# A change to a kernel

A Trainium2 kernel in Tile. Each change is traced through the code before it is run; then its result is given, and at the end why.

## The inputs

From the reference program:

~~~python
D_MODEL = 2048
BATCH = 1
SEQ = 512
DEPTH = 1
MIX_WIDTH = D_MODEL
CONV_CH = MIX_WIDTH // 2
CONV_GROUPS = 8
CONV_K = 31
GDN_HEAD_DIM = 128
GDN_V_HEADS = (MIX_WIDTH // 2) // GDN_HEAD_DIM
GDN_QK_HEADS = GDN_V_HEADS // 2
GDN_K_WIDTH = GDN_QK_HEADS * GDN_HEAD_DIM
GDN_V_WIDTH = GDN_V_HEADS * GDN_HEAD_DIM
SHORT_CONV_K = 4
CHUNK = 64
D_FF = ((8 * D_MODEL // 3 + 255) // 256) * 256
FFN_CONV_K = 3
EPS = 1e-6
IN_WIDTH = 2 * CONV_CH + 2 * GDN_K_WIDTH + 2 * GDN_V_WIDTH + 2 * GDN_V_HEADS
kernel_name = "hymba_style_conformer_conv_gated_deltanet_convffn"
_drawn_inputs = setup_inputs
def setup_inputs(seed: int = 0) -> dict:
    key = jax.random.key(seed)
    ks = jax.random.split(key, 24)
    L = DEPTH
    def nrm(k, shape, scale):
        return jax.random.normal(k, shape, jnp.float32) * scale
    dt = jnp.exp(jax.random.uniform(ks[10], (L, GDN_V_HEADS), jnp.float32,
                                    np.log(1e-3).astype(np.float32), np.log(1e-1).astype(np.float32)))
    return {
        "x": nrm(ks[0], (BATCH, SEQ, D_MODEL), 1.0),
        "mix_norm_g": 1.0 + nrm(ks[1], (L, D_MODEL), 0.02),
        "w_in": nrm(ks[2], (L, D_MODEL, IN_WIDTH), D_MODEL ** -0.5),
        "conv_dw_w": nrm(ks[3], (L, CONV_K, CONV_CH), CONV_K ** -0.5),
        "conv_dw_b": nrm(ks[4], (L, CONV_CH), 0.02),
        "conv_ln_g": 1.0 + nrm(ks[5], (L, CONV_CH), 0.02),
        "conv_ln_b": nrm(ks[6], (L, CONV_CH), 0.02),
        "conv_pw_w": nrm(ks[7], (L, CONV_CH, CONV_CH), CONV_CH ** -0.5),
        "conv_pw_b": nrm(ks[8], (L, CONV_CH), 0.02),
        "gdn_conv_w": nrm(ks[9], (L, SHORT_CONV_K, 2 * GDN_K_WIDTH + GDN_V_WIDTH), SHORT_CONV_K ** -0.5),
        "gdn_a_log": jnp.log(jax.random.uniform(ks[11], (L, GDN_V_HEADS), jnp.float32, 1.0, 16.0)),
        "gdn_dt_bias": dt + jnp.log(-jnp.expm1(-dt)),
        "gdn_norm_g": 1.0 + nrm(ks[12], (L, GDN_HEAD_DIM), 0.02),
        "w_out": nrm(ks[13], (L, MIX_WIDTH, D_MODEL), MIX_WIDTH ** -0.5),
        "ffn_norm_g": 1.0 + nrm(ks[14], (L, D_MODEL), 0.02),
        "w_up": nrm(ks[15], (L, D_MODEL, 2 * D_FF), D_MODEL ** -0.5),
        "ffn_conv_w": nrm(ks[16], (L, FFN_CONV_K, D_FF), FFN_CONV_K ** -0.5),
        "ffn_conv_b": nrm(ks[17], (L, D_FF), 0.02),
        "w_down": nrm(ks[18], (L, D_FF, D_MODEL), D_FF ** -0.5),
        "final_norm_g": 1.0 + nrm(ks[19], (D_MODEL,), 0.02),
    }
def setup_inputs(seed=0):
    import zlib
    import numpy as np
    out = dict(_drawn_inputs(seed))
    spreads = {}
    factors = {'mix_norm_g': 3.407,
     'conv_dw_b': 19.443,
     'conv_ln_g': 44.416,
     'conv_ln_b': 52.816,
     'conv_pw_b': 35.264,
     'gdn_norm_g': 7.378,
     'ffn_norm_g': 11.71,
     'ffn_conv_b': 16.857,
     'final_norm_g': 8.491}
    for name, (base, spread) in spreads.items():
        noise = np.random.default_rng([zlib.crc32(name.encode()), seed]).standard_normal(out[name].shape)
        drawn = base * np.exp(spread * noise) if base else spread * noise
        out[name] = __import__('jax').numpy.asarray(drawn.astype(out[name].dtype))
    for name, factor in factors.items():
        out[name] = (out[name] * factor).astype(out[name].dtype)
    return out
~~~

## The kernel

This version passes the check below. Parts that the changes do not touch are left out, as marked.

~~~python
import heapq
from collections import deque
from contextlib import ExitStack
import numpy as np
import concourse.bacc as _bacc
import concourse.bass as bass
import concourse.tile as tile
from concourse import mybir
from concourse._compat import with_exitstack
from concourse.bass_utils import run_bass_kernel_spmd
F32 = mybir.dt.float32
F32R = mybir.dt.float32r
AF = mybir.ActivationFunctionType
ALU = mybir.AluOpType
AX = mybir.AxisListType
P = 128
T = 512
NB = 4
D = 2048
KT = D // P
CH = 1024
NC = CH // P
NH = 8
NG = 4
DFF = 5632
NF = DFF // P
CHUNKS = 4
FC = NF // CHUNKS
EPS = 1e-6
TAPS = 31
ORDER = [
    ("a", 0), ("a", 1), ("g", 0), ("a", 2), ("g", 1), ("a", 3), ("g", 2), ("a", 4), ("g", 3),
    ("a", 5), ("a", 6), ("a", 7),
] + [("z", h) for h in range(NH)]
H2_LEFT = 22
TAP_PRIORITY = -600
COLS = [
    ("mix_g", KT), ("ffn_g", KT), ("fin_g", KT),
    ("dw_w", NC * TAPS), ("dw_b", NC), ("ln_g", NC), ("ln_b", NC), ("pw_b", NC),
    ("qkv_w", 16 * 4), ("norm_g", 1), ("fc_w", NF * 3), ("fc_b", NF),
    ("a_log", NH), ("dt_bias", NH),
]
OFF = {}
NP_ = 0
# ... lines 45 to 47 left out
CONSTS = [("ident", P), ("upper", P), ("strict", P), ("ones", P), ("m32", 64), ("sel", 16)]
COFF = {}
NCST = 0
for _n, _c in CONSTS:
    COFF[_n] = NCST
    NCST += _c
class Event:
    def __init__(self):
        self.done = False
        self.waiters = []
class Flow:
    LEAD = 1.2
    def __init__(self, nc):
        self.nc = nc
        self.pe = 0.0
        self.dve = 0.0
        self.heap = []
        self.seq = 0
        self.jobs = deque()
    def spawn(self, gen, delay=0.0, event=None):
        ev = event or Event()
        self._push(self.pe + delay, gen, ev)
        return ev
    def _push(self, t, gen, ev):
        heapq.heappush(self.heap, (t, self.seq, gen, ev))
        self.seq += 1
    def finish(self, ev):
        ev.done = True
        for w in ev.waiters:
            w[0] -= 1
            if w[0] == 0:
                self._push(self.pe + w[3], w[1], w[2])
    def run(self):
        while self.heap and self.heap[0][0] <= self.pe:
            _, _, gen, ev = heapq.heappop(self.heap)
            try:
                r = next(gen)
            except StopIteration:
                self.finish(ev)
                continue
            if isinstance(r, (int, float)):
                self._push(self.pe + r, gen, ev)
            else:
                events, after = r
                left = [e for e in events if not e.done]
                if not left:
                    self._push(self.pe + after, gen, ev)
                else:
                    w = [len(left), gen, ev, after]
                    for e in left:
                        e.waiters.append(w)
    def pump(self):
        self.dve = max(self.dve, self.pe)
        while self.jobs and self.dve < self.pe + self.LEAD:
            if next(self.jobs[0], None) is None:
                self.jobs.popleft()
    def tick(self):
        self.run()
        self.pump()
    def drain(self, events):
        while not all(e.done for e in events):
            self.pe = max(self.pe + 0.5, self.heap[0][0] if self.heap else 0.0) if not self.jobs else self.pe + 0.5
            self.tick()
    def settle(self, n):
        while len(self.jobs) > n:
            self.pe += 0.5
            self.tick()
    def matmul(self, out, lhsT, rhs, start=True, stop=True):
        n = int(np.prod(rhs.shape[1:]))
        self.pe += max(n * (1 if rhs.dtype == F32R else 4) / 2400.0, 0.025) + 0.0025
        self.nc.tensor.matmul(out, lhsT=lhsT, rhs=rhs, start=start, stop=stop)
    def transpose(self, out, in_, identity):
        self.pe += 4 * identity.shape[1] / 2400.0 + 0.0025
        self.nc.tensor.transpose(out=out, in_=in_, identity=identity)
    def __getattr__(self, name):
        f = getattr(self.nc.vector, name)
        def call(*args, **kw):
            out = kw["out"] if "out" in kw else args[0]
            self.dve = max(self.dve, self.pe) + (int(np.prod(out.shape[1:])) + 66) / 960.0 + 0.06
            return f(*args, **kw)
        return call
@with_exitstack
def tile_trunk(ctx: ExitStack, tc: tile.TileContext, xT, w_k, w_ba, w_m, pw, w_out, w_up, w_down, par_d, cst_d, out):
    nc = tc.nc
    fl = Flow(nc)
    V = fl
    ctx.enter_context(tc.manual_schedule(engines={mybir.EngineType.PE}))
    cpool = ctx.enter_context(tc.tile_pool(name="const", bufs=1))
    wpool = ctx.enter_context(tc.tile_pool(name="wts", bufs=1))
    apool = ctx.enter_context(tc.tile_pool(name="acts", bufs=1))
    cctx, gctx = ExitStack(), ExitStack()
    bpool = cctx.enter_context(tc.tile_pool(name="conf", bufs=1, side="right"))
    gpool = gctx.enter_context(tc.tile_pool(name="gdn", bufs=1))
    acc_ps = ctx.enter_context(tc.tile_pool(name="acc_ps", bufs=1, space=bass.MemoryType.PSUM))
    misc_ps = ctx.enter_context(tc.tile_pool(name="misc_ps", bufs=1, space=bass.MemoryType.PSUM))
    dram = ctx.enter_context(tc.tile_pool(name="scratch", bufs=1, space=bass.MemoryType.DRAM))
    uid = [0]
    def nm(s):
        uid[0] += 1
        return f"{s}_{uid[0]}"
    def A(name, dt=F32R):
        return apool.tile([P, T], dt, tag="a", bufs=32, name=nm(name))
    G_BUFS = {"kk": 8, "cv": 4, "qs": 2, "vb": 4, "qkd": 3, "qkm": 1, "o": 2, "oT": 1, "nL": 2}
    C_BUFS = {"u": 5, "ca": 2, "cf": 3, "y": 1}
    def B(tag, name, dt=F32, shape=(P, T)):
        if tag in C_BUFS:
            return bpool.tile(list(shape), dt, tag=tag, bufs=C_BUFS[tag], name=nm(name))
        return gpool.tile(list(shape), dt, tag=tag, bufs=G_BUFS[tag], name=nm(name))
    def DE(name, shape):
        return gpool.tile(list(shape), F32, tag="DE", bufs=4, name=nm(name))
    def acc(name="acc"):
        return acc_ps.tile([P, T], F32, tag="acc", bufs=4, name=nm(name))
    def misc(name="misc"):
        return misc_ps.tile([P, T], F32, tag="misc", bufs=4, name=nm(name))
    def sm(name, cols, bufs=2, rows=P, pool=None):
        return (pool or gpool).tile([rows, cols], F32, tag=name, bufs=bufs, name=nm(name))
    par = cpool.tile([P, NP_], F32, name="par")
    cst = cpool.tile([P, NCST], F32, name="cst")
    nc.scalar.dma_start(par[:, 0:KT], par_d[:, 0:KT])
    nc.gpsimd.dma_start(cst, cst_d)
    nc.gpsimd.dma_start(par[:, KT:], par_d[:, KT:])
    def pc(n, i=0, w=1):
        return par[:, OFF[n] + i : OFF[n] + i + w]
    def cc(n, w):
        return cst[:, COFF[n] : COFF[n] + w]
# ... lines 173 to 178 left out
    mhalf = cpool.tile([P, 32], F32, name="mhalf")
    nc.gpsimd.memset(mhalf, -0.5)
    def b4(ap):
        return ap.unsqueeze(1).to_broadcast([P, NB, P])
    def b4s(ap):
        return ap.unsqueeze(2).to_broadcast([P, NB, P])
    def v4(ap):
        return ap.rearrange("p (b c) -> p b c", b=NB)
    def blk(b):
        return slice(b * P, (b + 1) * P)
    def rsqrt_pow(src, cols, name, pool=None):
        r = sm(name, cols, bufs=4, pool=pool)
        nc.gpsimd.tensor_tensor(out=r, in0=src, in1=mhalf[:, 0:cols], op=ALU.pow)
        return r
    def split_w(src, n, piece=512, first=False):
        raw = wpool.tile([P, 1024], F32, tag="raw", bufs=3, name=nm("wraw"))
        out_ = []
        with tc.high_priority(offset=4000):
            if first:
                for o in range(0, n, piece):
                    nc.sync.dma_start(raw[:, o : o + piece], src[:, o : o + piece])
            else:
                nc.sync.dma_start(raw[:, :n], src)
            for o in range(0, n, piece):
                w = min(piece, n - o)
                hi = wpool.tile([P, 512], F32R, tag="hi", bufs=4, name=nm("whi"))
                lo = wpool.tile([P, 512], F32R, tag="lo", bufs=4, name=nm("wlo"))
                nc.scalar.copy(out=hi[:, :w], in_=raw[:, o : o + w])
                V.tensor_tensor(out=lo[:, :w], in0=raw[:, o : o + w], in1=hi[:, :w].bitcast(F32), op=ALU.subtract)
                out_.append((hi, lo))
        return out_
    def mm3(ps, whi, wlo, xhi, xlo, first, last):
        fl.matmul(ps, lhsT=whi, rhs=xhi, start=first, stop=False)
        fl.matmul(ps, lhsT=whi, rhs=xlo, start=False, stop=False)
        fl.matmul(ps, lhsT=wlo, rhs=xhi, start=False, stop=last)
        fl.tick()
    def mtile(src, xs):
        ps = acc()
        n = len(xs)
        for k0 in range(0, n, 8):
            kk = min(8, n - k0)
            parts = split_w(src[:, k0 * P : (k0 + kk) * P], kk * P)
            for j in range(kk):
                hi, lo = parts[j // 4]
                sl = blk(j % 4)
                k = k0 + j
                mm3(ps, hi[:, sl], lo[:, sl], xs[k][0], xs[k][1], k == 0, k == n - 1)
        return ps
    def split_scaled(src, g, name, alloc):
        hi = alloc(name + "h", F32R)
        lo = alloc(name + "l", F32R)
        nc.scalar.activation(out=hi, in_=src, func=AF.Copy, scale=g)
        V.scalar_tensor_tensor(out=lo, in0=src, scalar=g, in1=hi.bitcast(F32), op0=ALU.mult, op1=ALU.subtract)
        return hi, lo
    def split_plain(src, name):
        hi = A(name + "h")
        lo = A(name + "l")
        nc.scalar.copy(out=hi, in_=src)
        V.tensor_tensor(out=lo, in0=src, in1=hi.bitcast(F32), op=ALU.subtract)
        return hi, lo
    def add_square(src, total, alloc):
        if total is None:
            total = alloc("sqsum")
            nc.scalar.activation(out=total, in_=src, func=AF.Square)
        else:
            sq = alloc("sq")
            nc.scalar.activation(out=sq, in_=src, func=AF.Square)
            V.tensor_tensor(out=total, in0=total, in1=sq, op=ALU.add)
        return total
    def rms_stats(total, bcast, alloc):
        ps = misc("stat")
        for b in range(NB):
            fl.matmul(ps[:, b : b + 1], lhsT=total[:, blk(b)], rhs=ones[:, 0:1])
        ms = sm("ms", NB, pool=cpool)
        V.tensor_scalar(out=ms, in0=ps[:, 0:NB], scalar1=1.0 / D, scalar2=EPS, op0=ALU.mult, op1=ALU.add)
        r = rsqrt_pow(ms, NB, "rstd", cpool)
        dg = alloc("diag")
        for b in range(NB):
            V.tensor_scalar_mul(dg[:, blk(b)], ident, r[:, b : b + 1])
        yield 3.0
        ps2 = misc("statb")
        fl.matmul(ps2, lhsT=ones, rhs=dg)
        nc.scalar.copy(out=bcast, in_=ps2)
        return r
    def rstd_tile(name):
        return cpool.tile([P, T], F32, tag="rstdb", bufs=1, name=name)
    rstd_bc = rstd_tile("rstd1_bc")
    scr_n = dram.tile([NH * NB, P, P], F32, name="scr_n")
    scr_d = dram.tile([NH, P, T], F32, name="scr_d")
    scr_y = dram.tile([NC, P, T], F32, name="scr_y")
    scr_o = dram.tile([NH, P, T], F32, name="scr_o")
    scr_t = dram.tile([P, 32, 32], F32, name="scr_t")
    scr_e = dram.tile([P, 32, 32], F32, name="scr_e")
    def nrows(h):
        return scr_n[h * NB : (h + 1) * NB].rearrange("b i j -> i b j")
    xg = []
    total = None
    k_ps = [acc() for _ in range(3)]
    ba_ps = misc("ba")
    baw = B("cv", "baw")
    bah = [DE("bah", (P, 8, P)) for _ in range(2)]
    xtmp = lambda name: B("kk" if name == "x" else "vb", name)
    nc.gpsimd.dma_start(baw[:, 0 : KT * 16], w_ba)
    nc.gpsimd.memset(baw[:, KT * 16 :], 0.0)
    zpad = baw[:, KT * 16 : KT * 16 + 96].unsqueeze(1).to_broadcast([P, 8, 96])
    for i in range(2):
        src = baw[:, i * 128 : (i + 1) * 128].rearrange("p (k c) -> p k c", k=8)
        nc.scalar.copy(out=bah[i][:, :, 0:16].bitcast(F32R), in_=src)
        V.tensor_tensor(out=bah[i][:, :, 16:32].bitcast(F32R), in0=src, in1=bah[i][:, :, 0:16], op=ALU.subtract)
        V.tensor_copy(bah[i][:, :, 32:P].bitcast(F32R), zpad)
    parts = []
    for k in range(KT):
        xs = xtmp("x")
        with tc.high_priority(offset=4000):
            nc.sync.dma_start(xs, xT[k])
        if k % 2 == 0:
            parts = split_w(w_k[:, k * 384 : (k + 2) * 384], 768, piece=384, first=k == 0)
        hi, lo = split_scaled(xs, pc("mix_g", k), "xg", A)
        if total is None:
            total = B("cf", "sqsum")
            nc.scalar.activation(out=total, in_=xs, func=AF.Square)
        else:
            add_square(xs, total, xtmp)
        xg.append((hi, lo))
        whi, wlo = parts[k % 2]
        for m in range(3):
            mm3(k_ps[m], whi[:, blk(m)], wlo[:, blk(m)], hi, lo, k == 0, k == KT - 1)
        bw = bah[k // 8][:, k % 8, :].bitcast(F32R)
        fl.matmul(ba_ps, lhsT=bw, rhs=hi, start=k == 0, stop=False)
        fl.matmul(ba_ps, lhsT=bw, rhs=lo, start=False, stop=k == KT - 1)
    gt = {n: gpool.tile([P, w], F32, name=n) for n, w in (
        ("beta", 32), ("nbeta", 32), ("graw", 32), ("ea", NH), ("eg", 96), ("nbeg", 32), ("baT", 64))}
    beta, nbeta, graw, ea, eg, nbeg = [gt[n] for n in ("beta", "nbeta", "graw", "ea", "eg", "nbeg")]
    baT = gt["baT"].rearrange("p (c b) -> p c b", b=NB)
    stat_ev, g_ev = Event(), Event()
    def first_stats():
        ba_sb = B("cv", "ba_sb")
        nc.scalar.copy(out=ba_sb[0:32, :], in_=ba_ps[0:32, :])
        rstd = yield from rms_stats(total, rstd_bc, lambda n: B("cf", n))
        fl.finish(stat_ev)
        bt = misc("bt")
        for b in range(NB):
            fl.matmul(bt[:, b * 16 : (b + 1) * 16], lhsT=ba_sb[0:32, blk(b)], rhs=sel)
        V.tensor_tensor(
            out=baT, in0=bt[:, 0:64].rearrange("p (b c) -> p c b", b=NB),
            in1=rstd.unsqueeze(1).to_broadcast([P, 16, NB]), op=ALU.mult)
        bF = gt["baT"]
        nc.scalar.activation(out=beta, in_=bF[:, 0:32], func=AF.Sigmoid)
        V.tensor_scalar_mul(nbeta, beta, -1.0)
        sp = [sm(f"sp{i}", 32, 1) for i in range(6)]
        ay = sp[0]
        V.tensor_tensor(
            out=ay.rearrange("p (h b) -> p h b", h=NH), in0=baT[:, 8:16, :],
            in1=pc("dt_bias", 0, NH).unsqueeze(2).to_broadcast([P, NH, NB]), op=ALU.add)
        V.scalar_tensor_tensor(out=sp[1], in0=ay, scalar=-1.0, in1=ay, op0=ALU.mult, op1=ALU.min)
        nc.scalar.activation(out=sp[1], in_=sp[1], func=AF.Exp)
        nc.scalar.activation(out=ea, in_=pc("a_log", 0, NH), func=AF.Exp)
        V.tensor_scalar_add(sp[2], sp[1], 2.0)
        V.reciprocal(sp[2], sp[2])
        V.tensor_tensor(out=sp[2], in0=sp[1], in1=sp[2], op=ALU.mult)
        V.tensor_tensor(out=sp[3], in0=sp[2], in1=sp[2], op=ALU.mult)
        V.tensor_scalar_mul(sp[4], sp[3], 1.0 / 17.0)
        for n in (15, 13, 11, 9, 7, 5, 3):
            V.scalar_tensor_tensor(out=sp[4], in0=sp[4], scalar=1.0 / n, in1=sp[3], op0=ALU.add, op1=ALU.mult)
        V.scalar_tensor_tensor(out=sp[4], in0=sp[4], scalar=1.0, in1=sp[2], op0=ALU.add, op1=ALU.mult)
        V.tensor_scalar_max(sp[5], ay, 0.0)
        V.scalar_tensor_tensor(out=sp[5], in0=sp[4], scalar=2.0, in1=sp[5], op0=ALU.mult, op1=ALU.add)
        V.scalar_tensor_tensor(
            out=graw.rearrange("p (h b) -> p h b", h=NH), in0=sp[5].rearrange("p (h b) -> p h b", h=NH), scalar=-1.0,
            in1=ea.unsqueeze(2).to_broadcast([P, NH, NB]), op0=ALU.mult, op1=ALU.mult)
        fl.finish(g_ev)
        yield 8.0
        gps = misc("gps")
        fl.matmul(gps[:, 0:32], lhsT=upper, rhs=graw)
        fl.matmul(gps[:, 32:64], lhsT=strict, rhs=graw)
        fl.matmul(gps[:, 64:96], lhsT=ones, rhs=graw)
        nc.scalar.activation(out=eg, in_=gps[:, 0:96], func=AF.Exp)
        V.tensor_tensor(out=nbeg, in0=nbeta, in1=eg[:, 0:32], op=ALU.mult)
    def conv_silu(ps, ti, name, tag="cv"):
        raw = B("cv", name + "r")
        V.tensor_tensor(out=raw, in0=ps, in1=rstd_bc, op=ALU.mult)
        a = B("cv", name + "a")
        nc.scalar.activation(out=a, in_=raw, func=AF.Copy, scale=pc("qkv_w", ti * 4 + 3))
        for s in (1, 2, 3):
            V.scalar_tensor_tensor(
                out=a[:, s:], in0=raw[:, : T - s], scalar=pc("qkv_w", ti * 4 + 3 - s), in1=a[:, s:],
                op0=ALU.mult, op1=ALU.add)
        r = B(tag, name + "s")
        nc.scalar.activation(out=r, in_=a, func=AF.Silu)
        return r
    def square(t, name):
        sq = B("cv", name)
        nc.scalar.activation(out=sq, in_=t, func=AF.Square)
        return sq
    def inv_norm(sq, mul, name):
        ps = misc("l2")
        for b in range(NB):
            fl.matmul(ps[:, b : b + 1], lhsT=sq[:, blk(b)], rhs=ones[:, 0:1])
        a = sm("l2a", NB)
        V.tensor_scalar(out=a, in0=ps[:, 0:NB], scalar1=EPS, scalar2=mul, op0=ALU.add, op1=ALU.mult)
        return rsqrt_pow(a, NB, name)
    def transpose4(src):
        ps = misc("tr")
        for b in range(NB):
            fl.transpose(out=ps[:, blk(b)], in_=src[:, blk(b)], identity=ident)
        return ps
    kT, ktok = [None] * NG, [None] * NG
    ls, ti_ = DE("ls", (P, 32, 32)), DE("ti", (P, 32, 32))
    def k_chain(g, ps, prev):
        yield [stat_ev], 1.0
        ks = conv_silu(ps, 4 + g, "k")
        sq = square(ks, "l2sq")
        yield [g_ev], 9.0 + 3.0 * g
        slg = []
        for h in (2 * g, 2 * g + 1):
            t = B("vb", "slg")
            nc.gpsimd.tensor_tensor(out=v4(t), in0=b4(strict), in1=b4s(graw[:, h * NB : (h + 1) * NB]), op=ALU.mult)
            slg.append(t)
        rk = inv_norm(sq, 1.0, "rk")
        tp = transpose4(ks)
        kt = B("kk", "ktok")
        V.tensor_tensor(out=v4(kt), in0=v4(tp), in1=b4s(rk), op=ALU.mult)
        yield 3.5
        tp2 = transpose4(kt)
        kTg = B("kk", "kT")
        nc.scalar.copy(out=kTg, in_=tp2)
        yield prev[:-1], 1.5
        kk = misc("kk")
        for b in range(NB):
            fl.matmul(kk[:, blk(b)], lhsT=kTg[:, blk(b)], rhs=kTg[:, blk(b)])
        kkm = B("qkm", "kkm")
        V.tensor_tensor(out=v4(kkm), in0=v4(kk), in1=b4(strict), op=ALU.mult)
        decs = []
        for i in range(2):
            h = 2 * g + i
            dp = misc("dec")
            fl.matmul(dp, lhsT=upper, rhs=slg[i])
            dec = B(("qkd", "o")[g % 2], "dec")
            nc.scalar.activation(out=dec, in_=dp, func=AF.Exp)
            nl = B(("nL", "qs")[g % 2], "nL")
            for b in range(NB):
                V.scalar_tensor_tensor(
                    out=nl[:, blk(b)], in0=kkm[:, blk(b)], scalar=nbeta[:, h * NB + b : h * NB + b + 1],
                    in1=dec[:, blk(b)], op0=ALU.mult, op1=ALU.mult)
            nc.gpsimd.dma_start(nrows(h), v4(nl))
            decs.append(dec)
        for d in range(4):
            dd = slice(d * 32, (d + 1) * 32)
            nc.gpsimd.dma_start(ls[d * 32 + g * 8 : d * 32 + g * 8 + 8], scr_n[g * 8 : (g + 1) * 8, dd, dd])
        kT[g], ktok[g] = kTg, kt
        yield 2.5
        for i in range(2):
            tp3 = transpose4(decs[i])
            nc.scalar.copy(out=decs[i], in_=tp3)
            nc.scalar.dma_start(scr_d[2 * g + i], decs[i])
    def inversion(chains):
        nc.gpsimd.memset(ti_, 0.0)
        nc.gpsimd.memset(ti_.rearrange("p i j -> p (i j)")[:, 0 : 1024 : 33], 1.0)
        yield chains, 3.0
        tmp = B("qkm", "invt")
        for j in range(31):
            n, w = 31 - j, j + 1
            tv = tmp[:, 0 : n * w].rearrange("p (a b) -> p a b", b=w)
            V.tensor_tensor(
                out=tv, in0=ls[:, j + 1 :, j : j + 1].to_broadcast([P, n, w]),
                in1=ti_[:, j : j + 1, 0:w].to_broadcast([P, n, w]), op=ALU.mult)
            V.tensor_tensor(out=ti_[:, j + 1 :, 0:w], in0=ti_[:, j + 1 :, 0:w], in1=tv, op=ALU.add)
            if j % 4 == 3:
                yield 2.0
        nc.gpsimd.dma_start(scr_t, ti_)
        nc.scalar.copy(out=ls, in_=ti_.rearrange("p i j -> p j i"))
        nc.scalar.dma_start(scr_e, ls)
    def inverses(g, before, E, evs):
        yield before, 0.0
        DEg = []
        for scr in (scr_t, scr_e):
            t = DE("DEm", (P, 8, P))
            nc.gpsimd.memset(t, 0.0)
            for d in range(4):
                dd = slice(d * 32, (d + 1) * 32)
                nc.gpsimd.dma_start(
                    t[dd, :, dd], scr[d * 32 + g * 8 : d * 32 + g * 8 + 8].rearrange("b i j -> i b j"))
            DEg.append(t.rearrange("p b c -> p (b c)"))
        for i in range(2):
            fl.spawn(inverse(2 * g + i, DEg, E), 9.0 + 1.0 * i, evs[i])
    def inverse(h, DEg, E):
        Dm, Em = [t[:, h % 2 * T : (h % 2 + 1) * T] for t in DEg]
        nl = B("nL", "nLr")
        nc.gpsimd.dma_start(v4(nl), nrows(h))
        yield 3.0
        bc = v4(Em).rearrange("p b (x y c) -> p b x y c", x=2, y=2)[:, :, :, 1, :]
        q64 = lambda b: slice(b * 64, (b + 1) * 64)
        y = misc("y1")
        for b in range(NB):
            fl.matmul(y[:, q64(b)], lhsT=nl[:, blk(b)], rhs=bc[:, b])
        yt = sm("yt", 256, 1)
        y3 = lambda t: t[:, 0:256].rearrange("p (b c) -> p b c", b=NB)
        V.tensor_tensor(out=y3(yt), in0=y3(y), in1=m32.unsqueeze(1).to_broadcast([P, NB, 64]), op=ALU.mult)
        yield 1.8
        e1 = misc("e1")
        for b in range(NB):
            fl.matmul(e1[:, q64(b)], lhsT=Dm[:, blk(b)], rhs=yt[:, q64(b)])
        V.tensor_tensor(out=bc, in0=bc, in1=e1[:, 0:256].rearrange("p (b x c) -> p b x c", b=NB, x=2), op=ALU.add)
        yield 1.8
        d2p = misc("d2p")
        for b in range(NB):
            fl.transpose(out=d2p[0:64, q64(b)], in_=Em[0:64, b * P : b * P + 64], identity=ident[0:64, 0:64])
        d2 = sm("d2", 256, 1, rows=64)
        nc.scalar.copy(out=d2, in_=d2p[0:64, 0:256])
        y2p = misc("y2p")
        for b in range(NB):
            fl.matmul(y2p[0:64, q64(b)], lhsT=nl[:, b * P : b * P + 64], rhs=Em[:, b * P + 64 : (b + 1) * P])
        y2 = sm("y2", 256, 1, rows=64)
        nc.scalar.copy(out=y2, in_=y2p[0:64, 0:256])
        yield 2.2
        e2 = misc("e2")
        for b in range(NB):
            fl.matmul(e2[0:64, q64(b)], lhsT=d2[:, q64(b)], rhs=y2[:, q64(b)])
        nc.scalar.copy(out=v4(Em)[0:64, :, 64:P], in_=y3(e2)[0:64])
        E[h] = Em
        yield 1.0
    E, vb, qst = {}, {}, {}
    def q_task(g, ps, k_ev):
        qs = conv_silu(ps, g, "q", "qs")
        sq = square(qs, "l2sq")
# ... lines 504 to 509 left out
        V.tensor_tensor(out=v4(qkm), in0=v4(qk), in1=b4(upper), op=ALU.mult)
# ... lines 511 to 521 left out
    def v_task(h, ps):
        vs = conv_silu(ps, 8 + h, "v")
        yield 5.5
        tp = transpose4(vs)
        t = B("vb", "vb")
        V.tensor_tensor(out=v4(t), in0=v4(tp), in1=b4s(beta[:, h * NB : (h + 1) * NB]), op=ALU.mult)
        vb[h] = t
    def scan(g, events):
# ... lines 530 to 596 left out
        for i in range(2):
# ... lines 598 to 600 left out
            nc.scalar.dma_start(scr_o[2 * g + i], t)
            yield 1.5
    ln_ev = [Event() for _ in range(NC)]
    def conformer(c, pgate, pval):
        sg = B("cf", "sg")
        V.tensor_tensor(out=sg, in0=pgate, in1=rstd_bc, op=ALU.mult)
        nc.scalar.activation(out=sg, in_=sg, func=AF.Sigmoid)
        u = B("u", "u")
        V.tensor_tensor(out=u, in0=pval, in1=rstd_bc, op=ALU.mult)
        V.tensor_tensor(out=u, in0=u, in1=sg, op=ALU.mult)
        fl.jobs.append(conv31(c, u))
    def conv31(c, u):
        a = B("ca", "cacc")
        nc.scalar.activation(
            out=a, in_=u, func=AF.Identity, scale=pc("dw_w", c * TAPS + TAPS - 1), bias=pc("dw_b", c))
        for s in range(1, TAPS):
            with tc.high_priority(offset=TAP_PRIORITY):
                V.scalar_tensor_tensor(
                    out=a[:, s:], in0=u[:, : T - s], scalar=pc("dw_w", c * TAPS + TAPS - 1 - s), in1=a[:, s:],
                    op0=ALU.mult, op1=ALU.add)
            yield 1
        fl.spawn(layer_norm(c, a), fl.dve - fl.pe + 2.0, ln_ev[c])
    def layer_norm(c, a):
        tp = transpose4(a)
        bn = sm("bn", NB * 6, 1, pool=bpool)
        mv = sm("mv", NB * 2, pool=bpool)
        for b in range(NB):
            V.bn_stats(out=bn[:, b * 6 : (b + 1) * 6], in_=tp[:, blk(b)])
        for b in range(NB):
            V.bn_aggr(out=mv[:, b * 2 : (b + 1) * 2], in_=bn[:, b * 6 : (b + 1) * 6])
        mv2 = mv.rearrange("p (b c) -> p b c", c=2)
        va = sm("va", NB, pool=bpool)
        V.tensor_scalar_add(va.unsqueeze(2), mv2[:, :, 1:2], EPS)
        rl = rsqrt_pow(va, NB, "rl", bpool)
        nmr = sm("nmr", NB, pool=bpool)
        V.scalar_tensor_tensor(
            out=nmr.unsqueeze(2), in0=mv2[:, :, 0:1], scalar=-1.0, in1=rl.unsqueeze(2), op0=ALU.mult, op1=ALU.mult)
        n = B("cf", "lnn")
        for b in range(NB):
            nc.scalar.activation(
                out=n[:, blk(b)], in_=tp[:, blk(b)], func=AF.Identity, scale=rl[:, b : b + 1], bias=nmr[:, b : b + 1])
        yield 6.0
        tp2 = transpose4(n)
        y = B("y", "y")
        nc.scalar.activation(out=y, in_=tp2, func=AF.Silu, scale=pc("ln_g", c), bias=pc("ln_b", c))
        nc.scalar.dma_start(scr_y[c], y)
    def z_task(h, ps, scan_ev):
        zs = B("kk", "z")
        V.tensor_tensor(out=zs, in0=ps, in1=rstd_bc, op=ALU.mult)
        nc.scalar.activation(out=zs, in_=zs, func=AF.Silu)
        outb[h] = zs
        yield [scan_ev], 0.0
        ot = B("oT", "oTr")
        nc.gpsimd.dma_start(ot, scr_o[h])
        V.tensor_tensor(out=zs, in0=zs, in1=ot, op=ALU.mult)
    wi = [0]
    def in_tile():
        wi[0] += 1
        return mtile(w_m[wi[0] - 1], xg)
    fl.spawn(first_stats(), 1.0)
    chains = []
    for g in range(3):
        chains.append(fl.spawn(k_chain(g, k_ps[g], chains[-2:]), 0.2 * g))
    k3 = in_tile()
    chains.append(fl.spawn(k_chain(3, k3, chains[-2:])))
    inv_ev = fl.spawn(inversion(chains))
    scan_ev, z_ev, outb = {}, [], [None] * NH
    for kind, i in ORDER:
        if kind == "a":
# ... lines 670 to 672 left out
        elif kind == "z":
            z_ev.append(fl.spawn(z_task(i, in_tile(), scan_ev[i // 2])))
        else:
            ee = [Event(), Event()]
            fl.spawn(inverses(i, [inv_ev] + [scan_ev[g] for g in (i - 2,) if g in scan_ev], E, ee))
            evs = ee + [fl.spawn(q_task(i, in_tile(), chains[i]))]
            for h in (2 * i, 2 * i + 1):
                evs.append(fl.spawn(v_task(h, in_tile())))
            scan_ev[i] = fl.spawn(scan(i, evs + [scan_ev[g] for g in (i - 1,) if g in scan_ev]))
    fl.drain(z_ev)
    obhl = [split_plain(o, "ob") for o in outb]
    gctx.close()
    late = ctx.enter_context(tc.tile_pool(name="late", bufs=1, reuse_waits="tile"))
    def L(name, dt=F32, tag="lt", bufs=4):
        return late.tile([P, T], dt, tag=tag, bufs=bufs, name=nm(name))
    yhl = [None] * NC
    def y_task(c):
        yield [ln_ev[c]], 0.0
        y = B("cf", "yr")
        nc.gpsimd.dma_start(y, scr_y[c])
        yhl[c] = split_plain(y, "y")
    y_ev = [fl.spawn(y_task(c)) for c in range(NC)]
    x2 = []
    for m in range(KT):
        t = L("x2", F32, "x2", KT)
        tc.keep_in_program_order(nc.sync.dma_start(t, xT[m]))
        ps = mtile(w_out[m][:, 0:1024], obhl)
        V.tensor_tensor(out=t, in0=t, in1=ps, op=ALU.add)
        x2.append(t)
    fl.drain(y_ev)
    ahl = []
    for m in range(NC):
        ps = mtile(pw[m], yhl)
        hi, lo = A("ah"), A("al")
        nc.scalar.activation(out=hi, in_=ps, func=AF.Identity, bias=pc("pw_b", m))
        V.scalar_tensor_tensor(
            out=lo, in0=ps, scalar=pc("pw_b", m), in1=hi.bitcast(F32), op0=ALU.add, op1=ALU.subtract)
        ahl.append((hi, lo))
    cctx.close()
    late2 = ctx.enter_context(tc.tile_pool(name="late2", bufs=1, side="right", reuse_waits="tile"))
    n2 = [0]
    def H2(name, dt):
        n2[0] += 1
        if n2[0] <= H2_LEFT:
            return L(name, dt, "h2", H2_LEFT)
        return late2.tile([P, T], dt, tag="h2", bufs=2 * KT - H2_LEFT, name=nm(name))
    h2 = []
    total = None
    for m in range(KT):
        ps = mtile(w_out[m][:, 1024:2048], ahl)
        t = x2[m]
        V.tensor_tensor(out=t, in0=t, in1=ps, op=ALU.add)
        h2.append(split_scaled(t, pc("ffn_g", m), "h2", H2))
        total = add_square(t, total, L)
    rstd2 = rstd_tile("rstd2_bc")
    fl.spawn(rms_stats(total, rstd2, L), 3.0)
    def ffn_tile(f):
        ps = mtile(w_up[2 * f], h2)
        raw = A("fg", F32)
        V.tensor_tensor(out=raw, in0=ps, in1=rstd2, op=ALU.mult)
        a = A("fa", F32)
        nc.scalar.activation(out=a, in_=raw, func=AF.Identity, scale=pc("fc_w", f * 3 + 2), bias=pc("fc_b", f))
        for s in (1, 2):
            V.scalar_tensor_tensor(
                out=a[:, s:], in0=raw[:, : T - s], scalar=pc("fc_w", f * 3 + 2 - s), in1=a[:, s:],
                op0=ALU.mult, op1=ALU.add)
        nc.scalar.activation(out=a, in_=a, func=AF.Silu)
        V.tensor_tensor(out=a, in0=a, in1=rstd2, op=ALU.mult)
        ps = mtile(w_up[2 * f + 1], h2)
        V.tensor_tensor(out=a, in0=a, in1=ps, op=ALU.mult)
        return split_plain(a, "act")
    def down(c, acts, total, last):
        for m in range(KT):
            ps = mtile(w_down[c, m], acts)
            V.tensor_tensor(out=x2[m], in0=x2[m], in1=ps, op=ALU.add)
            if last:
                total = add_square(x2[m], total, L)
        return total
    acts = {}
    for f in range(NF):
        acts[f] = ffn_tile(f)
        c = f // FC
        if f % FC == 0 and c > 0:
            down(c - 1, [acts[i] for i in range((c - 1) * FC, c * FC)], None, False)
    total = down(CHUNKS - 1, [acts[i] for i in range((CHUNKS - 1) * FC, NF)], None, True)
    rstd3 = rstd_tile("rstd3_bc")
    fl.drain([fl.spawn(rms_stats(total, rstd3, L))])
    for m in range(KT):
        V.scalar_tensor_tensor(
            out=x2[m], in0=x2[m], scalar=pc("fin_g", m), in1=rstd3, op0=ALU.mult, op1=ALU.mult)
        nc.sync.dma_start(out[m], x2[m])
def _tiles(w, kt):
    k, n = w.shape
    return np.ascontiguousarray(w.reshape(kt, P, n // P, P).transpose(2, 1, 0, 3).reshape(n // P, P, kt * P))
def _constants():
    c = np.zeros((P, NCST), np.float32)
    i = np.arange(P)
    c[:, COFF["ident"] : COFF["ident"] + P] = np.eye(P)
    c[:, COFF["upper"] : COFF["upper"] + P] = i[:, None] <= i[None, :]
    c[:, COFF["strict"] : COFF["strict"] + P] = i[:, None] > i[None, :]
    c[:, COFF["ones"] : COFF["ones"] + P] = 1.0
    n = np.concatenate([np.arange(32, 64), np.arange(96, 128)])
    c[:, COFF["m32"] : COFF["m32"] + 64] = (i[:, None] // 64 == n[None, :] // 64) & (i[:, None] % 64 < 32)
    c[0:32, COFF["sel"] : COFF["sel"] + 16] = np.concatenate([np.eye(16), np.eye(16)])
    return c
def kernel(**inputs):
    a = {k: np.asarray(v) for k, v in inputs.items()}
    def cols(v, n):
        return v.reshape(n, P).T
    xT = np.ascontiguousarray(a["x"][0].T).reshape(KT, P, T)
# ... lines 783 to 785 left out
    k0 = 20
    v0 = 24
    z0 = 32
    w_k = np.ascontiguousarray(
        wt[k0 : k0 + 3].reshape(3, P, KT, P).transpose(1, 2, 0, 3).reshape(P, KT * 384))
# ... lines 791 to 793 left out
    w_m = np.ascontiguousarray(wt[order])
    w_ba = np.ascontiguousarray(w_in[:, 5120:].reshape(KT, P, 16).transpose(1, 0, 2).reshape(P, KT * 16))
    pw = _tiles(a["conv_pw_w"][0], NC)
    w_out = _tiles(np.roll(a["w_out"][0], -CH, axis=0), KT)
    up = _tiles(a["w_up"][0], KT)
    w_up = np.ascontiguousarray(np.stack([up[:NF], up[NF:]], 1).reshape(2 * NF, P, KT * P))
    w_down = np.stack([_tiles(a["w_down"][0][c * FC * P : (c + 1) * FC * P], FC) for c in range(CHUNKS)])
    par = np.empty((P, NP_), np.float32)
    def put(n, v):
        par[:, OFF[n] : OFF[n] + v.shape[1]] = v
# ... lines 804 to 815 left out
    put("a_log", np.tile(a["gdn_a_log"], (P, 1)))
    put("dt_bias", np.tile(a["gdn_dt_bias"], (P, 1)))
# ... lines 818 to 823 left out
    aps = [nc.dram_tensor(k, v.shape, mybir.dt.from_np(v.dtype), kind="ExternalInput").ap() for k, v in arrays.items()]
    o = nc.dram_tensor("out_0_dram", (KT, P, T), F32, kind="ExternalOutput").ap()
# ... lines 826 to 833 left out
~~~

## The check

Each version is built for the chip and then run in the instruction-level simulator with its race detector on. The run must end, and the outputs must be finite and agree with the reference within bounds. A version can fail by a data race, a semaphore race, a deadlock, NaN or inf, wrong values, a read of memory that it has not written, or a refusal by the build. The simulator fills memory that was never written with NaN and refuses most reads of bytes that still belong to an earlier tile. Tile gives a tile its slot at its first write; tiles of one tag take their slots in the order in which the code first writes them, while other ready work may be reordered; a deadlock over slots is found when the kernel is built.

## Change 1, to the kernel above

~~~diff
--- before.py
+++ after.py
@@ -33,7 +33,6 @@
     ("a", 5), ("a", 6), ("a", 7),
 ] + [("z", h) for h in range(NH)]
 H2_LEFT = 22
-TAP_PRIORITY = -600
 COLS = [
     ("mix_g", KT), ("ffn_g", KT), ("fin_g", KT),
     ("dw_w", NC * TAPS), ("dw_b", NC), ("ln_g", NC), ("ln_b", NC), ("pw_b", NC),
@@ -64,6 +63,7 @@
         self.heap = []
         self.seq = 0
         self.jobs = deque()
+        self.width = 1
     def spawn(self, gen, delay=0.0, event=None):
         ev = event or Event()
         self._push(self.pe + delay, gen, ev)
@@ -99,8 +99,9 @@
     def pump(self):
         self.dve = max(self.dve, self.pe)
         while self.jobs and self.dve < self.pe + self.LEAD:
-            if next(self.jobs[0], None) is None:
-                self.jobs.popleft()
+            job = self.jobs.popleft()
+            if next(job, None) is not None:
+                self.jobs.insert(self.width - 1, job)
     def tick(self):
         self.run()
         self.pump()
@@ -131,7 +132,7 @@
     nc = tc.nc
     fl = Flow(nc)
     V = fl
-    ctx.enter_context(tc.manual_schedule(engines={mybir.EngineType.PE}))
+    ctx.enter_context(tc.manual_schedule(engines={mybir.EngineType.PE, mybir.EngineType.DVE}))
     cpool = ctx.enter_context(tc.tile_pool(name="const", bufs=1))
     wpool = ctx.enter_context(tc.tile_pool(name="wts", bufs=1))
     apool = ctx.enter_context(tc.tile_pool(name="acts", bufs=1))
@@ -190,40 +191,78 @@
         r = sm(name, cols, bufs=4, pool=pool)
         nc.gpsimd.tensor_tensor(out=r, in0=src, in1=mhalf[:, 0:cols], op=ALU.pow)
         return r
-    def split_w(src, n, piece=512, first=False):
-        raw = wpool.tile([P, 1024], F32, tag="raw", bufs=3, name=nm("wraw"))
-        out_ = []
+    plan, raws, pieces = [], [], deque()
+    nsplit = [0, 0]
+    def load_next():
+        i = len(raws)
+        if i < len(plan):
+            src, n, step = plan[i]
+            raw = wpool.tile([P, 1024], F32, tag="raw", bufs=3, name=nm("wraw"))
+            for o in range(0, n, n if i else step):
+                e = o + (n if i else step)
+                tc.keep_in_program_order(nc.sync.dma_start(raw[:, o:e], src[:, o:e]))
+            raws.append(raw)
+    def split_piece():
+        i, o = nsplit
+        if i >= len(plan):
+            return
+        n, step = plan[i][1:]
+        w = min(step, n - o)
+        src = raws[i][:, o : o + w]
+        hi = wpool.tile([P, 512], F32R, tag="hi", bufs=4, name=nm("whi"))
+        lo = wpool.tile([P, 512], F32R, tag="lo", bufs=4, name=nm("wlo"))
         with tc.high_priority(offset=4000):
-            if first:
-                for o in range(0, n, piece):
-                    nc.sync.dma_start(raw[:, o : o + piece], src[:, o : o + piece])
-            else:
-                nc.sync.dma_start(raw[:, :n], src)
-            for o in range(0, n, piece):
-                w = min(piece, n - o)
-                hi = wpool.tile([P, 512], F32R, tag="hi", bufs=4, name=nm("whi"))
-                lo = wpool.tile([P, 512], F32R, tag="lo", bufs=4, name=nm("wlo"))
-                nc.scalar.copy(out=hi[:, :w], in_=raw[:, o : o + w])
-                V.tensor_tensor(out=lo[:, :w], in0=raw[:, o : o + w], in1=hi[:, :w].bitcast(F32), op=ALU.subtract)
-                out_.append((hi, lo))
-        return out_
+            nc.scalar.copy(out=hi[:, :w], in_=src)
+        yield
+        V.tensor_tensor(out=lo[:, :w], in0=src, in1=hi[:, :w].bitcast(F32), op=ALU.subtract)
+        pieces.append((hi, lo))
+        if o + w < n:
+            nsplit[1] = o + w
+        else:
+            nsplit[:] = [i + 1, 0]
+            load_next()
     def mm3(ps, whi, wlo, xhi, xlo, first, last):
         fl.matmul(ps, lhsT=whi, rhs=xhi, start=first, stop=False)
         fl.matmul(ps, lhsT=whi, rhs=xlo, start=False, stop=False)
         fl.matmul(ps, lhsT=wlo, rhs=xhi, start=False, stop=last)
         fl.tick()
-    def mtile(src, xs):
+    def mtile(xs):
         ps = acc()
         n = len(xs)
-        for k0 in range(0, n, 8):
-            kk = min(8, n - k0)
-            parts = split_w(src[:, k0 * P : (k0 + kk) * P], kk * P)
-            for j in range(kk):
-                hi, lo = parts[j // 4]
-                sl = blk(j % 4)
-                k = k0 + j
+        k = 0
+        while k < n:
+            hi, lo = pieces.popleft()
+            step = split_piece()
+            for j in range(min(4, n - k, 8 - k % 8)):
+                sl = blk(j)
                 mm3(ps, hi[:, sl], lo[:, sl], xs[k][0], xs[k][1], k == 0, k == n - 1)
+                next(step, None)
+                k += 1
+            for _ in step:
+                pass
         return ps
+    def plan_tile(src, n):
+        for o in range(0, n, 1024):
+            plan.append((src[:, o : min(o + 1024, n)], min(1024, n - o), 512))
+    def plan_all():
+        for k in range(0, KT, 2):
+            plan.append((w_k[:, k * 384 : (k + 2) * 384], 768, 384))
+        for i in range(w_m.shape[0]):
+            plan_tile(w_m[i], D)
+        for m in range(KT):
+            plan_tile(w_out[m][:, 0:1024], 1024)
+        for m in range(NC):
+            plan_tile(pw[m], 1024)
+        for m in range(KT):
+            plan_tile(w_out[m][:, 1024:2048], 1024)
+        for f in range(NF):
+            plan_tile(w_up[2 * f], D)
+            plan_tile(w_up[2 * f + 1], D)
+            if f % FC == 0 and f:
+                for m in range(KT):
+                    plan_tile(w_down[f // FC - 1, m], FC * P)
+        for m in range(KT):
+            plan_tile(w_down[CHUNKS - 1, m], FC * P)
     def split_scaled(src, g, name, alloc):
         hi = alloc(name + "h", F32R)
         lo = alloc(name + "l", F32R)
@@ -267,8 +306,7 @@
     scr_d = dram.tile([NH, P, T], F32, name="scr_d")
     scr_y = dram.tile([NC, P, T], F32, name="scr_y")
     scr_o = dram.tile([NH, P, T], F32, name="scr_o")
-    scr_t = dram.tile([P, 32, 32], F32, name="scr_t")
-    scr_e = dram.tile([P, 32, 32], F32, name="scr_e")
+    scr_s, scr_t, scr_e = [dram.tile([NH * NB, P, 32], F32, name=n) for n in ("scr_s", "scr_t", "scr_e")]
     def nrows(h):
         return scr_n[h * NB : (h + 1) * NB].rearrange("b i j -> i b j")
     xg = []
@@ -286,13 +324,22 @@
         nc.scalar.copy(out=bah[i][:, :, 0:16].bitcast(F32R), in_=src)
         V.tensor_tensor(out=bah[i][:, :, 16:32].bitcast(F32R), in0=src, in1=bah[i][:, :, 0:16], op=ALU.subtract)
         V.tensor_copy(bah[i][:, :, 32:P].bitcast(F32R), zpad)
-    parts = []
+    plan_all()
+    xts = []
+    def load_x():
+        xs = B("kk", "x")
+        tc.keep_in_program_order(nc.sync.dma_start(xs, xT[len(xts)]))
+        xts.append(xs)
+    load_x()
+    for _ in range(3):
+        load_next()
+        load_x()
+        load_x()
     for k in range(KT):
-        xs = xtmp("x")
-        with tc.high_priority(offset=4000):
-            nc.sync.dma_start(xs, xT[k])
-        if k % 2 == 0:
-            parts = split_w(w_k[:, k * 384 : (k + 2) * 384], 768, piece=384, first=k == 0)
+        for _ in range(1 if k else 2):
+            for _ in split_piece():
+                pass
+        xs = xts[k]
         hi, lo = split_scaled(xs, pc("mix_g", k), "xg", A)
         if total is None:
             total = B("cf", "sqsum")
@@ -300,12 +347,17 @@
         else:
             add_square(xs, total, xtmp)
         xg.append((hi, lo))
-        whi, wlo = parts[k % 2]
+        whi, wlo = pieces.popleft()
         for m in range(3):
             mm3(k_ps[m], whi[:, blk(m)], wlo[:, blk(m)], hi, lo, k == 0, k == KT - 1)
         bw = bah[k // 8][:, k % 8, :].bitcast(F32R)
         fl.matmul(ba_ps, lhsT=bw, rhs=hi, start=k == 0, stop=False)
         fl.matmul(ba_ps, lhsT=bw, rhs=lo, start=False, stop=k == KT - 1)
+        if len(xts) < KT:
+            load_x()
+    for _ in range(2):
+        for _ in split_piece():
+            pass
     gt = {n: gpool.tile([P, w], F32, name=n) for n, w in (
         ("beta", 32), ("nbeta", 32), ("graw", 32), ("ea", NH), ("eg", 96), ("nbeg", 32), ("baT", 64))}
     beta, nbeta, graw, ea, eg, nbeg = [gt[n] for n in ("beta", "nbeta", "graw", "ea", "eg", "nbeg")]
@@ -420,11 +472,16 @@
                 V.scalar_tensor_tensor(
                     out=nl[:, blk(b)], in0=kkm[:, blk(b)], scalar=nbeta[:, h * NB + b : h * NB + b + 1],
                     in1=dec[:, blk(b)], op0=ALU.mult, op1=ALU.mult)
-            nc.gpsimd.dma_start(nrows(h), v4(nl))
+            nlc = sm("nlc", 128).rearrange("p (b j) -> p b j", b=NB)
+            for d in range(4):
+                dd = slice(d * 32, (d + 1) * 32)
+                nc.gpsimd.tensor_copy(nlc[dd], v4(nl)[dd, :, dd])
+            nc.gpsimd.dma_start(scr_s[h * NB : (h + 1) * NB].rearrange("b p j -> p b j"), nlc)
+            nc.scalar.dma_start(nrows(h), v4(nl))
             decs.append(dec)
-        for d in range(4):
-            dd = slice(d * 32, (d + 1) * 32)
-            nc.gpsimd.dma_start(ls[d * 32 + g * 8 : d * 32 + g * 8 + 8], scr_n[g * 8 : (g + 1) * 8, dd, dd])
+        nc.gpsimd.dma_start(
+            ls[g * 32 : (g + 1) * 32].rearrange("p i j -> p (i j)"),
+            scr_s[g * 8 : (g + 1) * 8].rearrange("b (d i) j -> (b d) (i j)", d=4))
         kT[g], ktok[g] = kTg, kt
         yield 2.5
         for i in range(2):
@@ -434,7 +491,9 @@
     def inversion(chains):
         nc.gpsimd.memset(ti_, 0.0)
         nc.gpsimd.memset(ti_.rearrange("p i j -> p (i j)")[:, 0 : 1024 : 33], 1.0)
-        yield chains, 3.0
+        yield chains, 8.0
+        fl.jobs.appendleft(inversion_steps())
+    def inversion_steps():
         tmp = B("qkm", "invt")
         for j in range(31):
             n, w = 31 - j, j + 1
@@ -443,21 +502,23 @@
                 out=tv, in0=ls[:, j + 1 :, j : j + 1].to_broadcast([P, n, w]),
                 in1=ti_[:, j : j + 1, 0:w].to_broadcast([P, n, w]), op=ALU.mult)
             V.tensor_tensor(out=ti_[:, j + 1 :, 0:w], in0=ti_[:, j + 1 :, 0:w], in1=tv, op=ALU.add)
-            if j % 4 == 3:
-                yield 2.0
-        nc.gpsimd.dma_start(scr_t, ti_)
+            yield 1
+        flat = lambda scr: scr.rearrange("b (d i) j -> (b d) (i j)", d=4)
+        nc.gpsimd.dma_start(flat(scr_t), ti_.rearrange("p i j -> p (i j)"))
         nc.scalar.copy(out=ls, in_=ti_.rearrange("p i j -> p j i"))
-        nc.scalar.dma_start(scr_e, ls)
+        nc.scalar.dma_start(flat(scr_e), ls.rearrange("p i j -> p (i j)"))
+        fl.spawn(iter(()), 5.0, inv_ev)
     def inverses(g, before, E, evs):
         yield before, 0.0
         DEg = []
         for scr in (scr_t, scr_e):
             t = DE("DEm", (P, 8, P))
             nc.gpsimd.memset(t, 0.0)
+            c = sm("DEc", 256).rearrange("p (b j) -> p b j", b=8)
+            nc.gpsimd.dma_start(c, scr[g * 8 : (g + 1) * 8].rearrange("b p j -> p b j"))
             for d in range(4):
                 dd = slice(d * 32, (d + 1) * 32)
-                nc.gpsimd.dma_start(
-                    t[dd, :, dd], scr[d * 32 + g * 8 : d * 32 + g * 8 + 8].rearrange("b i j -> i b j"))
+                nc.gpsimd.tensor_copy(t[dd, :, dd], c[dd])
             DEg.append(t.rearrange("p b c -> p (b c)"))
         for i in range(2):
             fl.spawn(inverse(2 * g + i, DEg, E), 9.0 + 1.0 * i, evs[i])
@@ -614,10 +675,9 @@
         nc.scalar.activation(
             out=a, in_=u, func=AF.Identity, scale=pc("dw_w", c * TAPS + TAPS - 1), bias=pc("dw_b", c))
         for s in range(1, TAPS):
-            with tc.high_priority(offset=TAP_PRIORITY):
-                V.scalar_tensor_tensor(
-                    out=a[:, s:], in0=u[:, : T - s], scalar=pc("dw_w", c * TAPS + TAPS - 1 - s), in1=a[:, s:],
-                    op0=ALU.mult, op1=ALU.add)
+            V.scalar_tensor_tensor(
+                out=a[:, s:], in0=u[:, : T - s], scalar=pc("dw_w", c * TAPS + TAPS - 1 - s), in1=a[:, s:],
+                op0=ALU.mult, op1=ALU.add)
             yield 1
         fl.spawn(layer_norm(c, a), fl.dve - fl.pe + 2.0, ln_ev[c])
     def layer_norm(c, a):
@@ -653,17 +713,16 @@
         ot = B("oT", "oTr")
         nc.gpsimd.dma_start(ot, scr_o[h])
         V.tensor_tensor(out=zs, in0=zs, in1=ot, op=ALU.mult)
-    wi = [0]
     def in_tile():
-        wi[0] += 1
-        return mtile(w_m[wi[0] - 1], xg)
+        return mtile(xg)
     fl.spawn(first_stats(), 1.0)
     chains = []
     for g in range(3):
         chains.append(fl.spawn(k_chain(g, k_ps[g], chains[-2:]), 0.2 * g))
     k3 = in_tile()
     chains.append(fl.spawn(k_chain(3, k3, chains[-2:])))
-    inv_ev = fl.spawn(inversion(chains))
+    inv_ev = Event()
+    fl.spawn(inversion(chains))
     scan_ev, z_ev, outb = {}, [], [None] * NH
     for kind, i in ORDER:
         if kind == "a":
@@ -696,13 +755,13 @@
     for m in range(KT):
         t = L("x2", F32, "x2", KT)
         tc.keep_in_program_order(nc.sync.dma_start(t, xT[m]))
-        ps = mtile(w_out[m][:, 0:1024], obhl)
+        ps = mtile(obhl)
         V.tensor_tensor(out=t, in0=t, in1=ps, op=ALU.add)
         x2.append(t)
     fl.drain(y_ev)
     ahl = []
     for m in range(NC):
-        ps = mtile(pw[m], yhl)
+        ps = mtile(yhl)
         hi, lo = A("ah"), A("al")
         nc.scalar.activation(out=hi, in_=ps, func=AF.Identity, bias=pc("pw_b", m))
         V.scalar_tensor_tensor(
@@ -719,7 +778,7 @@
     h2 = []
     total = None
     for m in range(KT):
-        ps = mtile(w_out[m][:, 1024:2048], ahl)
+        ps = mtile(ahl)
         t = x2[m]
         V.tensor_tensor(out=t, in0=t, in1=ps, op=ALU.add)
         h2.append(split_scaled(t, pc("ffn_g", m), "h2", H2))
@@ -727,7 +786,7 @@
     rstd2 = rstd_tile("rstd2_bc")
     fl.spawn(rms_stats(total, rstd2, L), 3.0)
     def ffn_tile(f):
-        ps = mtile(w_up[2 * f], h2)
+        ps = mtile(h2)
         raw = A("fg", F32)
         V.tensor_tensor(out=raw, in0=ps, in1=rstd2, op=ALU.mult)
         a = A("fa", F32)
@@ -738,12 +797,12 @@
                 op0=ALU.mult, op1=ALU.add)
         nc.scalar.activation(out=a, in_=a, func=AF.Silu)
         V.tensor_tensor(out=a, in0=a, in1=rstd2, op=ALU.mult)
-        ps = mtile(w_up[2 * f + 1], h2)
+        ps = mtile(h2)
         V.tensor_tensor(out=a, in0=a, in1=ps, op=ALU.mult)
         return split_plain(a, "act")
     def down(c, acts, total, last):
         for m in range(KT):
-            ps = mtile(w_down[c, m], acts)
+            ps = mtile(acts)
             V.tensor_tensor(out=x2[m], in0=x2[m], in1=ps, op=ALU.add)
             if last:
                 total = add_square(x2[m], total, L)
~~~

### Trace

1. The hunks, in order.
- `TAP_PRIORITY` and its `high_priority` block go; the conv taps are otherwise the same.
- `Flow.width = 1`; `pump` pops a job and reinserts it at index 0.
- `manual_schedule` now names PE and DVE.
- `split_w` becomes `plan`, `load_next`, `split_piece` and `pieces`: tags raw (3), hi and lo (4 each). `mtile` pops pieces.
- `scr_t` and `scr_e` become [32, 128, 32]; `scr_s` is new.
- x loads (tag kk, 8 slots) are hoisted up to seven ahead.
- `k_chain` adds `nlc` and a DMA through `scr_s`; `ls` is filled with 32 partitions per g.
- `inversion` hands its steps to `fl.jobs`; `inv_ev` is finished by a spawned empty iterator.
- `inverses` loads `DEc` and spreads it with gpsimd copies.
- Callers drop their weight argument.

2. Does the plan order match use? The plan gives 8 entries of `w_k` (768, step 384), then `w_m`, `w_out` left, `pw`, `w_out` right, and per f two up tiles, with `w_down[f // FC - 1]` after f = 11, 22, 33, and the last down at the end. The loop calls `ffn_tile(f)` and then `down(c - 1, ...)` at the same f. For FC = 11 a tile is 1024 + 384: pieces 512, 512, 384; `min(4, n - k, 8 - k % 8)` gives 4, 4, 3. They match. The `a` branch and the host's `order` are left out.

3. Are hi, lo and raw safe in code order? The k loop makes 2 + 15 splits and pops 16; two more splits leave pieces 16, 17, 18. While `mtile` works on piece p it splits p+3, into the slot of p−1, whose matmuls are already issued. Raw i+3 is loaded after the last split of raw i. For x, the end of trip 1 loads x[8] over x[0], whose ACT and DVE reads were issued in trip 0. Nothing here waits on later code.

4. Are the new layouts consistent? `nlc[dd]` takes partitions 32d..32d+31, columns dd, so `scr_s[hb, 32d+i, j]` is the diagonal block. `"b (d i) j -> (b d) (i j)"` gives partition b*4+d, 32 per g. `flat(scr_t)` inverts this, and `c[dd]` copied to `t[dd, :, dd]` restores it. gpsimd touches SBUF only, with matching start partitions. DRAM tiles are pool tiles, so Tile orders write and read. Space grows by 1 KiB for `nlc` and 2 KiB for `DEc`.

5. What does DVE in manual order change? PE was already emitted in program order. Now a DVE instruction whose tile has no slot stops every later DVE instruction, where earlier the scheduler could pass it. So any tag is suspect whose first write on DVE is emitted before the last read of the tile it must replace. Take `"cv": 4`.

6. `k_chain` for g = 0, 1, 2 is spawned with delays 0, 0.2, 0.4, and each stops at `yield [stat_ev], 1.0`. `fl.finish(stat_ev)` pushes all three for the same time, `self.pe + 1.0`. `first_stats` goes on to `fl.finish(g_ev)` without another yield, so the stats DVE work is emitted first. Then one `run()` resumes all three, since all are due at the same time; `conv_silu` and `square` add nothing to `pe`.

7. Slots A to D of cv, with baw and ba_sb already fully read.
- Chain 0: raw0 = A, a0 = B, ks0 = C, sq0 = D. It yields at `yield [g_ev], 9.0 + 3.0 * g`. A and B become free; C and D have their last reads only afterwards, by `transpose4(ks)` and `inv_norm(sq, ...)`.
- Chain 1: raw1 = A, a1 = B; ks1 goes into A after the taps, sq1 into B after the Silu. It yields for 12.
- Chain 2: raw2 is first written by `V.tensor_tensor(out=raw, in0=ps, in1=rstd_bc, ...)`. All four slots hold ks0, sq0, ks1, sq1.
A free-pool choice of slot has been assumed, the kindest reading; strict rotation would stop sooner, at ks1.

8. So raw2 sits at the head of the DVE order until chain 0's matmuls on sq0 or transposes on ks0 run. Can PE reach them? They are emitted 9 units of `pe` later. One `mm3` costs 3 × (512/2400 + 0.0025) = 0.6475.
- From the start of the k3 tile, `first_stats` (delay 1.0) runs after mm3 number 2 at 1.295; four small matmuls take it to about 1.40, and it resumes at 4.40, i.e. after number 7 at about 4.64.
- The `ps2` matmul adds 0.856, giving 5.49, so the chains are due at 6.49. After the bt matmuls `pe` is 5.61. Number 8 gives 6.26, number 9 gives 6.91: the three chains run there.
- Chain 0 is due again at 15.91. The gps matmuls add about 0.16, so that is after mm3 number 23.

9. Which pieces are split before raw2? Numbers 1–4 use piece 16, 5–8 piece 17, 9–12 piece 18. Pieces 19 and 20 were split during 16 and 17. At number 9 `fl.tick()` runs inside `mm3`, before `next(step, None)`; hence `lo` of piece 21 is emitted on DVE after raw2. Pieces 18, 19, 20 feed numbers 9 to 20. Number 21 needs piece 21.

10. The cycle: mm3 number 21 on PE waits for `V.tensor_tensor(out=lo[:, :w], ...)` of piece 21; that stands behind raw2 on DVE; raw2 waits for a cv slot; the slot is released by chain 0's `inv_norm` matmuls and `transpose4`, which stand behind number 23 on PE. Could ACT break it? ks2 and sq2 come after raw2 and free nothing. Could k_chain(3) help? It is spawned after number 16 and only adds another raw to the same queue. The margin is three mm3, so rounding does not remove it. Before the change raw2 waited too, but the piece subtractions could pass it on DVE, so PE went on to number 23.

11. The rest, briefly. `ca` (2) is reused about 20 units after its layer norm is due, which is comfortable. Whether `u` (5) is throttled depends on omitted lines of the `a` branch. `inv_ev` is finished once `inversion_steps` has ended and 5.0 more has passed, with `drain` ticking both heap and jobs. The `scan` and `q_task` lines are partly left out, and nothing above uses them.

12. Weighing: the plan, the layouts and the buffers for weights close. The cv tag does not: three chains hold two tiles each across a yield, against four slots, with DVE now in code order. That wait cycle depends on program order rather than on timing in the chip, and it is found while the kernel is built, ahead of any numeric result. The forecast is a deadlock over slots.

Verdict before the run: it deadlocks (chance of passing: 9 in 100).

### Result

The version deadlocked.

~~~text
DeadlockException: Deadlock detected!
Tile wraw_157_670 (needed by I-671, InstDMACopy from kernel.py::203) is waiting for a slot of tag 'raw' of pool 'wts' (bufs=3); all of that tag's slots are held by wraw_108_478, wraw_119_524, wraw_132_566.
Tile slg_190_813 (needed by I-814, InstTensorTensor from kernel.py::447) is waiting for a slot of tag 'vb' of pool 'gdn' (bufs=4); all of that tag's slots are held by slg_171_745, slg_172_747, slg_180_777, slg_181_779.
Tile whi_178_771 (needed by I-773, InstTensorCopy from kernel.py::215) is waiting for a slot of tag 'hi' of pool 'wts' (bufs=4); all of that tag's slots are held by whi_155_663, whi_158_681, whi_161_700, whi_169_735.
Tile kr_151_652 (needed by I-653, InstTensorTensor from kernel.py::128) is waiting for a slot of tag 'cv' of pool 'gdn' (bufs=4); all of that tag's slots are held by ks_145_637, ks_149_648, l2sq_146_639, l2sq_150_650.
If the tiles on a line above must be live at the same time, raise bufs= for their tag or give some of them another tag.
  line 885, in kernel: with tile.TileContext(nc) as tc:
~~~

## Trying a fix

Steps 7 to 10 found it: kr_151_652 is raw2, and ks_145, l2sq_146, ks_149 and l2sq_150 fill the four cv slots; whi_178 and wraw_157 queue behind it. Chain g must emit its conv after chain g−2's reads; four extra KiB of slots would strain SBUF.

~~~diff
--- before.py
+++ after.py
@@ -436,10 +436,11 @@
         return ps
     kT, ktok = [None] * NG, [None] * NG
+    ks_ev = [Event() for _ in range(NG)]
     ls, ti_ = DE("ls", (P, 32, 32)), DE("ti", (P, 32, 32))
     def k_chain(g, ps, prev):
-        yield [stat_ev], 1.0
+        yield [stat_ev] + ([ks_ev[g - 2]] if g > 1 else []), 1.0
         ks = conv_silu(ps, 4 + g, "k")
         sq = square(ks, "l2sq")
-        yield [g_ev], 9.0 + 3.0 * g
+        yield [g_ev], 9.0 + (3.0 if g == 1 else 0.0)
         slg = []
         for h in (2 * g, 2 * g + 1):
@@ -449,4 +450,5 @@
         rk = inv_norm(sq, 1.0, "rk")
         tp = transpose4(ks)
+        fl.finish(ks_ev[g])
         kt = B("kk", "ktok")
         V.tensor_tensor(out=v4(kt), in0=v4(tp), in1=b4s(rk), op=ALU.mult)
~~~

At most two chains now hold a ks and sq pair, and raw2 is emitted after the PE reads that free chain 0's pair. Chain 3 likewise follows chain 1 and, with the shorter wait, resumes at about its old time. The risk is a second DVE order fault, likely qkm with its single buffer between the inversion steps and `q_task`, or u, kk or vb around the omitted scan and `a` lines. The cv cycle itself should be gone. Chance of passing: 66 in 100.

The patched version passed the check.

The run confirms that the patched version builds and passes the check; it was not run on a chip. The patch cures the fault. It gives up the overlap of chain 2's convolution with chain 0's wait, and chain 3's with chain 1's. "must emit" overstates: `ks` and `sq` could also be given slots of other tags. Two more `cv` slots would hold three pairs, but the pools open together already take about 208 KiB of SBUF, so they would not fit. The shortened delay was not tested alone. The forecast's qkm and scan risks guessed at left-out lines.

## Why change 1 failed

With DVE in `manual_schedule`, a first write that waits for a slot blocks all later DVE work. The release must therefore not lie on PE behind a `mm3` that needs such later work. That rule comes from the code, which puts PE and DVE in written order; that the slots were held comes from the message. In the original kernel DVE was not manual, so a ready subtraction could likely pass the waiting `raw`.

On a chip. The build stops while the instructions are being ordered, so no program exists and nothing reaches a chip.

The trace in hindsight. The forecast was right, and steps 7 to 10 decided it. Their arithmetic holds on recount, including the margin of three `mm3`.

Step 7 assumed a free-pool choice of slot; `ks_149` holding a slot confirms it. Step 11 left `u` open behind omitted lines; the patched version passes with that part unchanged. The trace named no second fault, and none showed. Its account of the original kernel in step 10 is inference, not run.

To carry over. When an engine is moved to written order, count for each tag the tiles held across a generator's yield by all tasks that can hold them at the same time. Check that no first write on that engine waits for a release which is reached, on whatever engine, only through later work of the engine that waits.
